# A change to a kernel

A Trainium2 kernel in raw Bass for eight cores. Each change is traced through the code before it is run; then its result is given, and at the end why.

## The inputs

From the reference program:

~~~python
D_MODEL = 1024
BATCH = 16
SEQ = 2048
DEPTH = 2
A_GROUPS = 8
A_GROUP_DIM = D_MODEL // 16
A_DIM = A_GROUPS * A_GROUP_DIM
B_GROUPS = 8
B_GROUP_DIM = D_MODEL // 16
B_DIM = B_GROUPS * B_GROUP_DIM
MIX_DIM = A_DIM + B_DIM
IN_EVEN = 2 * A_DIM + 3 * B_DIM
A_CONV_WIDTH = 31
B_CONV_WIDTH = 3
CHUNK = 128
C_GROUPS = 8
C_GROUP_DIM = D_MODEL // 8
C_DIM = C_GROUPS * C_GROUP_DIM
D_FF = 4 * D_MODEL
N_EVEN = (DEPTH + 1) // 2
N_ODD = DEPTH // 2
RMS_EPS = 1e-6
LN_EPS = 1e-5
kernel_name = "hybrid_conformer_shortconv_gmlp_trunk"
def setup_inputs(seed: int = 0) -> dict:
    key = jax.random.key(seed)
    ks = iter(jax.random.split(key, 32))
    def nrm(shape, scale):
        return jax.random.normal(next(ks), shape, jnp.float32) * scale
    def gain(shape):
        return 1.0 + nrm(shape, 0.02)
    d = D_MODEL
    return {
        "x": nrm((BATCH, SEQ, d), 1.0),
        "ev_norm_g": gain((N_EVEN, d)),
        "ev_w_in": nrm((N_EVEN, d, IN_EVEN), d ** -0.5),
        "ev_conv_a_w": nrm((N_EVEN, A_CONV_WIDTH, A_DIM), A_CONV_WIDTH ** -0.5),
        "ev_conv_a_b": nrm((N_EVEN, A_DIM), 0.02),
        "ev_ln_a_g": gain((N_EVEN, A_DIM)),
        "ev_ln_a_b": nrm((N_EVEN, A_DIM), 0.02),
        "ev_conv_b_w": nrm((N_EVEN, B_CONV_WIDTH, B_DIM), B_CONV_WIDTH ** -0.5),
        "ev_w_out": nrm((N_EVEN, MIX_DIM, d), MIX_DIM ** -0.5),
        "od_norm_g": gain((N_ODD, d)),
        "od_w_in": nrm((N_ODD, d, 2 * C_DIM), d ** -0.5),
        "od_b_in": nrm((N_ODD, 2 * C_DIM), 0.02),
        "od_ln_v_g": gain((N_ODD, C_DIM)),
        "od_ln_v_b": nrm((N_ODD, C_DIM), 0.02),
        "od_w_s": nrm((N_ODD, C_GROUPS, CHUNK, CHUNK), CHUNK ** -0.5),
        "od_b_s": gain((N_ODD, C_GROUPS, CHUNK)),
        "od_w_out": nrm((N_ODD, C_DIM, d), C_DIM ** -0.5),
        "mlp_norm_g": gain((DEPTH, d)),
        "mlp_w1": nrm((DEPTH, d, D_FF), d ** -0.5),
        "mlp_w2": nrm((DEPTH, D_FF, d), D_FF ** -0.5),
        "final_norm_g": gain((d,)),
    }
~~~

## The kernel

This version passes the check below. Parts that the changes do not touch are left out, as marked.

~~~python
import contextlib
from collections import namedtuple
import numpy as np
import concourse.bass as bass
import concourse.mybir as mybir
from concourse.bass_utils import run_bass_kernel_spmd
F32 = mybir.dt.float32
BF16 = mybir.dt.bfloat16
AF = mybir.ActivationFunctionType
ALU = mybir.AluOpType
NCORES = 8
TOK = 4096
T = 1024
NTB = 8
NSLOT = 5
N_MT = 4
RMS_EPS = 1e-6
LN_EPS = 1e-5
SM_G = 0
SM_CB = 40
SM_BU = 52
SM_LNGV = 60
SM_LNBV = 68
SM_CAB = 76
SM_LNG = 92
SM_LNB = 108
SM_N = 124
class Signal:
    def __init__(self, sem, step, known):
        self.sem, self.step, self.known = sem, step, known
        self.n = 0
        self.at = {}
        self.seen = {}
    def done(self, key):
        self.n += self.step
        self.at[key] = self.n
        return self.step
    def __getitem__(self, key):
        return self.known.get(key, 1)
    def last(self, keys):
        return max(keys, key=lambda k: self[k])
    def news(self, who, key):
        if self.seen.get(who, 0) >= self[key]:
            return False
        self.seen[who] = self[key]
        return True
Step = namedtuple("Step", "do key bank piece buf col", defaults=(None, None, None, None))
UNIQUE = ([("ev_in", c) for c in range(5)] + [("ev_out", d) for d in range(2)]
# ... lines 49 to 52 left out
def mlp_pieces(L):
    r = []
    for fq in range(4):
        r += [("w1", L, 2 * fq), ("w1", L, 2 * fq + 1), ("w2", L, fq, 0), ("w2", L, fq, 1)]
    return r
def all_pieces():
    r = list(IN0)
    for mt in range(N_MT):
        r += [("ev_out", d) for d in range(2)] + mlp_pieces(0)
        r += [("od_in", c) for c in (2, 3, 0, 1)] + [("od_out", d) for d in range(2)]
        if mt + 1 < N_MT:
            r += IN0
        r += mlp_pieces(1)
    return r
PIECES = all_pieces()
def fin_in_place(mt, hf, c):
    return (mt, hf) == (N_MT - 1, 0) and c >= 4
class Order:
    def __init__(self):
        self.steps = []
        self.turn = 0
        self.held = set()
        self.used = 0
        self.loaded = 0
        self.slot = {}
        self.n_sig = 0
        self.n_r = 0
        self.whole()
    def add(self, do, *key, **f):
        self.steps.append(Step(do, (do,) + key, **f))
    def bank(self):
        while True:
            b = self.turn % 8
            self.turn += 1
            if b not in self.held:
                return b
    def take(self, n):
        self.used += n
        return list(range(self.used - n, self.used))
    def load(self, slot, old):
        i = self.loaded
        if i < len(PIECES):
            self.loaded += 1
            self.slot[i] = slot
            self.add("w_in", i, piece=i, buf=slot, col=old)
    def release(self, i):
        self.load(self.slot[i], i)
    def sq(self, n, mt, hf, pr):
        self.add("sq", n, mt, hf, pr)
    def acc(self, n, mt, hf, pr):
        self.add("acc", n, mt, hf, pr)
    def sums(self, n, mt, hf):
        self.add("ss", n, mt, hf, bank=self.bank())
    def rows(self, n, mt, hf, cs=range(8)):
        for c in cs:
            self.add("xw", n, mt, hf, c)
    def fin(self, mt, hf):
        for c in range(8):
            self.add("fin", mt, hf, c, buf=c // 2)
    def squares(self, n, mt, hf, pr):
        self.sq(n, mt, hf, pr)
        if n == 4:
            for c in (2 * pr, 2 * pr + 1):
                if not fin_in_place(mt, hf, c):
                    self.add("yg", mt, hf, c)
# ... lines 118 to 177 left out
        mt = N_MT - 1
# ... lines 179 to 205 left out
    def gated(self, do, mt, m, hf, ps, pv):
        bs = self.bank()
        bv = self.bank()
        self.add(do, mt, m, hf, bank=(bs, bv), piece=(ps, pv), buf=self.n_sig % 2)
        self.n_sig += 1
# ... lines 211 to 214 left out
        for hf in range(2):
# ... lines 216 to 228 left out
    def free_gates(self):
        for p in self.gates:
            self.release(p)
    def free_in(self):
        for p in (self.pc, self.pbv, self.pbg):
            self.release(p)
    def b_gates(self, mt, m):
        self.add("c_halo", mt, m)
        for hf in range(2):
            self.gated("cv", mt, m, hf, self.pc, self.pbv)
        self.add("c_halo_out", mt, m)
    def b_in(self, mt, m):
        self.b_gates(mt, m)
        self.add("taps", mt, m)
    def b_out(self, mt, m):
        for hf in range(2):
            self.add("bg", mt, m, hf, bank=self.bank(), piece=self.pbg)
    def b_branch(self, mt, m):
        self.b_in(mt, m)
        self.b_out(mt, m)
    def conv(self, mt, m, pr):
        self.add("conv", mt, m, pr, bank=self.bank(), buf=m if mt == 0 else 0)
    def load_cw(self, mt, m):
        self.add("cw_in", mt, m, buf=m if mt == 0 else 0)
    def ln_sums(self, mt):
        b = self.bank()
        self.add("ln_mm", mt, bank=b)
        self.add("ln_var", mt, bank=b)
    def norm_silu(self, mt, m):
        self.add("ln_norm", mt, m)
        self.silu(mt, m)
    def silu(self, mt, m):
        for i in range(4):
            self.add("silu", mt, 4 * m + i)
    def out(self, mt, first):
        p2 = self.take(2)
# ... lines 265 to 270 left out
        for hf in range(2):
# ... lines 272 to 276 left out
                n += 1
                self.summed(1, mt, hf, d)
                for go in first.get(n, ()):
                    go()
                if hf == 1 and d % 4 == 3:
                    self.release(p2[d // 4])
    def alone(self, mt):
        self.glu(mt, {1: [lambda: self.sq(0, 0, 1, 0), lambda: self.sq(0, 0, 1, 1), lambda: self.acc(0, 0, 1, 1)],
                      2: [lambda: self.sq(0, 0, 1, 2), lambda: self.acc(0, 0, 1, 2), lambda: self.sq(0, 0, 1, 3), lambda: self.acc(0, 0, 1, 3)],
                      3: [lambda: self.sums(0, 0, 1), lambda: self.rows(0, 0, 1)]})
        def conv(m):
            self.conv(mt, m, 0)
            self.conv(mt, m, 1)
        conv(0)
        self.free_gates()
        conv(1)
        self.b_gates(mt, 0)
        self.add("taps", mt, 0)
        conv(2)
        conv(3)
        self.b_gates(mt, 1)
        self.ln_sums(mt)
        self.norm_silu(mt, 0)
        self.add("taps", mt, 1)
        self.b_out(mt, 0)
        self.quadrants(mt, 0)
        self.add("ln_norm", mt, 1)
        self.b_gates(mt, 2)
        self.silu(mt, 1)
        self.b_out(mt, 1)
        self.add("ln_norm", mt, 2)
        self.quadrants(mt, 1)
        self.add("taps", mt, 2)
        self.b_gates(mt, 3)
        self.add("ln_norm", mt, 3)
        self.silu(mt, 2)
        self.quadrants(mt, 2)
        self.silu(mt, 3)
        self.b_out(mt, 2)
        self.add("taps", mt, 3)
        self.b_out(mt, 3)
        self.quadrants(mt, 3)
        self.free_in()
    def quadrants(self, mt, m):
        for g in range(4 * m, 4 * m + 4):
            self.add("to_mixT", mt, g)
    def ahead(self, mt):
        self.glu(mt, {1: [lambda: self.acc(3, mt - 1, 1, 3)], 4: [lambda: self.sums(3, mt - 1, 1)]})
        self.free_gates()
        self.load_cw(mt, 0)
        for m in range(4):
            self.b_branch(mt, m)
        self.free_in()
    def behind(self, mt, side):
        def at(k, fn, *a, **f):
            side.setdefault(k, []).append(lambda: fn(*a, **f))
        for m in range(4):
            fq, t0 = m // 2, (2, 14)[m % 2]
            at((fq, 1, t0), self.conv, mt, m, 0)
            at((fq, 1, t0 + 2), self.conv, mt, m, 1)
            if m < 3:
                at((fq, 1, t0 + 2), self.load_cw, mt, m + 1)
        at((2, 0, 6), self.ln_sums, mt)
        for m in range(4):
            at((2, 0, 9 + 2 * m), self.add, "ln_norm", mt, m)
        for g in range(16):
            at((2, 1, 1 + g), self.add, "silu", mt, g)
        at((2, 1, 16), self.add, "to_mix", mt)
        for m in range(4):
# ... lines 346 to 351 left out
        def u():
            c, hf = uq.pop(0)
            self.add("u", mt, c, hf, bank=self.bank(), piece=up[c // 4])
            if hf == 1 and c % 4 == 3:
                self.release(up[c // 4])
        def sp(tb):
            self.add("sp", mt, tb, bank=(self.bank(), self.bank()), buf=tb % 3)
        def y(tb):
            self.add("y", mt, tb, buf=tb % 3)
# ... lines 361 to 387 left out
        for hf in range(2):
# ... lines 389 to 422 left out
        for mt in range(N_MT):
# ... lines 424 to 426 left out
            def at(k, fn, *a):
                side.setdefault(k, []).append(lambda: fn(*a))
# ... lines 429 to 456 left out
ORDER = Order().steps
def build_program(known=None):
# ... lines 459 to 461 left out
    dram = lambda n, s, k="ExternalInput", dt=F32: nc.dram_tensor(n, s, dt, kind=k).ap()
# ... lines 463 to 469 left out
    with contextlib.ExitStack() as es:
        sb = lambda name, shape, dt=F32: es.enter_context(nc.sbuf_tensor(name, shape, dt))
# ... lines 472 to 487 left out
        ARENA = 97536
        arena = sb("arena", [128, ARENA // 4])
        banks = [es.enter_context(nc.psum_tensor(f"bank{i}", [128, 512], F32)) for i in range(8)]
        def place(off, n, dt=F32):
            nb = n * (2 if dt == BF16 else 4)
            assert off % 4 == 0 and nb % 4 == 0 and off + nb <= ARENA, (off, nb)
            ap = arena[:, off // 4:(off + nb) // 4]
            return ap.bitcast(BF16) if dt == BF16 else ap
        xnT = cols_f[:].bitcast(BF16).rearrange("p (m t) -> p m t", m=8)
        CW, XO, MO, AO = 38912, 48128, 56576, 72960
        hid = [place(16384 * i, 8 * T, BF16).rearrange("p (m t) -> p m t", m=8) for i in range(2)]
        rbuf = [place(32768 + 2048 * i, 512) for i in range(3)]
        cw = [ap.rearrange("p (i q n) -> p i q n", i=4, q=9)
              for ap in (place(CW, 4608, BF16), place(20512, 4608, BF16), cols_f[:, 0:2304].bitcast(BF16), place(MO, 4608, BF16))]
        cc = [place(4096 * i, 1024).rearrange("p (s n) -> p s n", s=4) for i in range(2)]
        sig = [place(8192 + 2048 * i, 512) for i in range(2)]
        cgP = [place(12288 + 4112 * i, 1028).rearrange("p (s n) -> p s n", s=4) for i in range(2)]
        X = place(XO, 16 * 264, BF16).rearrange("p (g n) -> p g n", g=16)
        sgate = place(XO, 4096, BF16).rearrange("p (i m n) -> p i m n", i=4, m=4)
        mixT = place(MO, 8192, BF16).rearrange("p (m t) -> p m t", m=8)
        aP = place(AO, 4096, BF16).rearrange("p (m s n) -> p m s n", m=4, s=4)
        a_conv = place(AO, 4096).rearrange("p (g n) -> p g n", g=16)
        a_alt = [ap.rearrange("p (g n) -> p g n", g=4) for ap in (cols_f[:, 2304:3328], place(34336, 1024))]
        mixA = place(AO, 4096, BF16).rearrange("p (s m n) -> p s m n", s=4, m=4)
        sqb = [[acc[:, i, :].rearrange("p (b n) -> p b n", b=2) for i in range(2)],
               [sqt[i][:, 1, :].rearrange("p (b n) -> p b n", b=2) for i in range(2)]]
        part = sqt[0][:, 0, :]
        ln_alone = [rs[:, 0, 0:256], rs[:, 0, 256:512], rs[:, 1, 0:256]]
        ln_beside = [place(93440 + 1024 * i, 256) for i in range(3)]
        rsm = place(77056, 1024).rearrange("p (f t) -> p f t", f=2)
        xs = [cols_f[:].rearrange("p (c t) -> p c t", c=8), place(0, 8 * 512).rearrange("p (c t) -> p c t", c=8)]
        tsum = sqt[1][:, 0, :].rearrange("p (g n) -> p g n", g=2)
        xn0 = place(81152, 8 * T, BF16).rearrange("p (m t) -> p m t", m=8)
        obuf = [place(81152 + 4096 * i, 1024).rearrange("p (c t) -> p c t", c=2) for i in range(4)]
        zq = cols_f[:].rearrange("p (z r c n) -> p z r c n", z=2, r=4, c=2)
        stage = place(CW, 8 * 512).rearrange("p (c t) -> p c t", c=8)
        uT = place(0, 8 * T, BF16).rearrange("p (m t) -> p m t", m=8)
        yT = place(16384, 8 * T, BF16).rearrange("p (m t) -> p m t", m=8)
        vhat = place(32768, 8 * 1024, BF16).rearrange("p (b c) -> p b c", b=8)
        svb = [place(49152 + 4096 * i, 1024).rearrange("p (g t) -> p g t", g=8) for i in range(3)]
        vbuf = [place(61440 + 4096 * i, 1024) for i in range(2)]
        vtmp = [place(69632 + 2048 * i, 512) for i in range(2)]
        b_v = place(73728, 1024)
        ws_f = place(MO, 1024).rearrange("p (g t) -> p g t", g=8)
        bs_bc = place(MO + 4096, 1024).rearrange("p (g t) -> p g t", g=8)
        ws_t = place(MO + 8192, 512).rearrange("p (g t) -> p g t", g=4)
        ws_n = place(MO + 10240, 1024, BF16)
        ones_f = place(MO + 12288, 128)
        signals = {}
        def signal(name, step=1):
            signals[name] = Signal(es.enter_context(nc.semaphore(name)), step, known.get(name, {}))
            return signals[name]
# ... lines 540 to 547 left out
        laida = signal("laida")
        silus = signal("silus")
        ygained = signal("ygained")
        scaled = signal("scaled")
# ... lines 552 to 563 left out
        gated = signal("gated")
        laid = signal("laid")
        suma = signal("suma")
        lned = signal("lned")
        vsum = signal("vsum")
        vstat = signal("vstat")
        sved = signal("sved")
        ended = signal("ended")
        blked = signal("blked")
        biased = signal("biased")
        summedp = signal("summedp")
        haloed = signal("haloed")
        centred = signal("centred")
        sumq = signal("sumq")
        ys = signal("ys")
        ready = signal("ready")
        vroot = signal("vroot")
        x_in = [[signal(f"x_in{i}_{p}", 16) for p in range(4)] for i in range(2)]
        st_in = signal("st_in", 16)
        w_in = [signal(f"w_in{i}", 16) for i in range(NSLOT)]
        wq_in = [[signal(f"wq_in{i}_{m}", 16) for m in range(4)] for i in range(2)]
        cw_in = [signal(f"cw_in{i}", 16) for i in range(4)]
        x_at = [signal(f"x_at{i}", 16) for i in range(2)]
        mix_at = signal("mix_at", 16)
        sm_in = signal("sm_in", 16)
        ws_in = signal("ws_in", 16)
        bs_in = signal("bs_in", 16)
        ws_out = signal("ws_out", 16)
        wsT_in = signal("wsT_in", 16)
        bv_in = signal("bv_in", 16)
        xs_in = [signal(f"xs_in{i}", 16) for i in range(2)]
        y_out = [signal(f"y_out{i}", 16) for i in range(4)]
        def a_rows(mt, g, n=1):
            return a_alt[g // 4 - 2][:, g % 4:g % 4 + n, :] if mt == 0 and g >= 8 else a_conv[:, g:g + n, :]
        def ln_rows(mt):
            return ln_beside if mt else ln_alone
        def factors(n, hf):
            return rsm[:, hf, :] if n == 1 else rs[:, hf, :]
        def cols(hf):
            return slice(hf * 512, (hf + 1) * 512)
        def h_done(n, mt, hf, pr):
            d = 2 * pr + 1
            return (("out", mt, hf, d), ("w2", 0, mt, 3, hf, d), ("od", mt, hf, d), ("w2", 1, mt, 3, hf, d))[n - 1]
        def quarter(qt):
            return slice(qt * 256, (qt + 1) * 256)
        def half_cols(ap, hf):
            return ap.rearrange("p s (b n) -> p s b n", n=32)[:, :, 4 * hf:4 * hf + 4, :]
        def by_phase(ap):
            return ap.rearrange("p (b s n) -> p s b n", b=4, s=4)
        def tensor_program(pe):
            held = {}
            last = {}
            def claim(b):
                if b in held:
                    sig_, k = held[b]
                    if sig_.news("pe", k):
                        pe.wait_ge(sig_.sem, sig_[k])
            def weights(i, k, m=None):
                last[i] = k
                if i < 2:
                    if wq_in[i][m].news("pe", i):
                        pe.wait_ge(wq_in[i][m].sem, wq_in[i][m][i])
                elif w_in[slot_of[i]].news("pe", i):
                    pe.wait_ge(w_in[slot_of[i]].sem, w_in[slot_of[i]][i])
                return ring[slot_of[i]]
            def columns_normed(n, mt, hf, c):
                if n in (1, 3):
                    if scaled.news("pe", ("xg", n, mt, hf, c)):
                        pe.wait_ge(scaled.sem, scaled["xg", n, mt, hf, c])
                elif normed.news("pe", ("xw", n, mt, hf, c)):
                    pe.wait_ge(normed.sem, normed["xw", n, mt, hf, c])
            def by_feature(i, k, m, b, src, hf, kcs=range(8), start=True, stop=True, n=None, mt=None, at=None, into=slice(None)):
                w = weights(i, k, m).rearrange("p (m k n) -> p m k n", m=4, k=8)
                if start:
                    claim(b)
                for kc in kcs:
                    if n is not None:
                        columns_normed(n, mt, hf, kc)
                    r = pe.matmul(banks[b][:, into], lhsT=w[:, m, kc, :], rhs=src[:, kc, at or cols(hf)],
                                  start=start and kc == kcs[0], stop=stop and kc == kcs[-1])
                r.then_inc(filled.sem, filled.done(k))
            for s in ORDER:
# ... lines 646 to 661 left out
                elif do == "w2":
                    _, L, mt, fq, hf, d = k
                    hk = hidden.last([("w1", L, mt, fq, hf, c) for c in range(8)])
                    if hidden.news("pe", hk):
                        pe.wait_ge(hidden.sem, hidden[hk])
                    by_feature(s.piece, k, d % 4, b, hid[fq % 2], hf)
                    held[b] = (hsum, k)
                elif do == "w2q":
                    _, qt, d = k
                    hk = hidden.last([("w1", 1, N_MT - 1, 3, 1, c) for c in range(8)])
                    if hidden.news("pe", hk):
                        pe.wait_ge(hidden.sem, hidden[hk])
# ... lines 674 to 718 left out
                            r = pe.matmul(banks[b[hb]][:, j * 128:(j + 1) * 128], lhsT=vhat[:, tb, g * 128:(g + 1) * 128],
                                          rhs=wsT_bf[:, g, :], start=True, stop=True)
                        r.then_inc(filled.sem, filled.done(k + (hb,)))
                        held[b[hb]] = (sved, k + (hb,))
                elif do == "od":
                    _, mt, hf, d = k
                    yk = ys.last([("y", mt, tb) for tb in range(4 * hf, 4 * hf + 4)])
                    if ys.news("pe", yk):
                        pe.wait_ge(ys.sem, ys[yk])
                    by_feature(s.piece, k, d % 4, b, yT, hf)
                    held[b] = (hsum, k)
                elif do in ("out_b", "out"):
                    _, mt, hf, d = k
                    if do == "out_b" or s.buf == "all":
                        gk = gated.last([("bg", mt, m, hf) for m in range(4)])
                        if gated.news("pe", gk):
                            pe.wait_ge(gated.sem, gated[gk])
                    if do == "out":
                        if mt:
                            lk = laid.last([("reorder", mt, m, h_) for m in range(4) for h_ in range(hf + 1)])
                            if laid.news("pe", lk):
                                pe.wait_ge(laid.sem, laid[lk])
                        else:
                            lk = ("to_mixT", 0, 15)
                            if laid.news("pe", lk):
                                pe.wait_ge(laid.sem, laid[lk])
                            if laida.news("pe", ("to_mixT", 0, 15)):
                                pe.wait_ge(laida.sem, laida["to_mixT", 0, 15])
                    kcs = range(4, 8) if do == "out_b" else range(8) if s.buf == "all" else range(4)
                    by_feature(s.piece, k, d % 4, b, mixT, hf, kcs, s.buf != "rest", s.buf != "open")
                    held[b] = (hsum, k)
                elif do == "conv":
                    _, mt, m, pr = k
                    if haloed.news("pe", ("x_halo", mt)):
                        pe.wait_ge(haloed.sem, haloed["x_halo", mt])
                    if mt == 0:
                        if pr == 0:
                            pe.wait_ge(xlaid.sem, xlaid["to_X", mt, m])
                            pe.wait_ge(xlaida.sem, xlaida["to_X", mt, m])
                    elif x_at[m // 2].news("pe", ("to_x", mt, m // 2)):
                        pe.wait_ge(x_at[m // 2].sem, x_at[m // 2]["to_x", mt, m // 2])
                    if cw_in[s.buf].news("pe", ("cw_in", mt, m)):
                        pe.wait_ge(cw_in[s.buf].sem, cw_in[s.buf]["cw_in", mt, m])
                    claim(b)
                    for gi in range(2):
                        i = pr * 2 + gi
                        for q in range(9):
# ... lines 766 to 778 left out
                elif do == "spatial_b":
# ... lines 780 to 785 left out
                    held[b] = (biased, k + ("t",))
            for i, k in last.items():
                filled.at["piece", i] = filled.at[k]
        def scalar_program(act):
# ... lines 790 to 793 left out
            for s in ORDER:
                do, k, b = s.do, s.key, s.bank
                if do == "sq":
# ... lines 797 to 810 left out
                    else:
# ... lines 812 to 816 left out
                        sq_into[pr % 2] = (summedp if n == 0 and mt > 0 else summed, ("acc", n, mt, hf, pr))
                    part_ = src[:, 2 * pr:2 * pr + 2, :] if src is stage else src[:, 2 * pr:2 * pr + 2, cols(hf)]
                    act.activation(out=dst, in_=part_, func=AF.Square).then_inc(squared.sem, squared.done(k))
                elif do == "ss":
# ... lines 821 to 834 left out
                    if n == 1 and hf == 0:
                        if mt:
                            act.wait_ge(laid.sem, laid["reorder", mt, 3, 1])
                    f = factors(n, hf)
                    act.wait_ge(filled.sem, filled[k])
# ... lines 840 to 863 left out
                elif do == "yg":
                    _, mt, hf, c = k
                    act.wait_ge(squared.sem, squared["sq", 4, mt, hf, c // 2])
                    act.activation(out=h[:, c, cols(hf)], in_=h[:, c, cols(hf)], func=AF.Copy,
                                   scale=sm[:, SM_G + 32 + c:SM_G + 33 + c]).then_inc(ygained.sem, ygained.done(k))
                elif do == "xg":
# ... lines 870 to 872 left out
                    act.wait_ge(hsum.sem, hsum[("out" if n == 1 else "od"), mt, hf, c])
                    act.activation(out=xnT[:, c, cols(hf)], in_=h[:, c, cols(hf)], func=AF.Copy,
                                   scale=sm[:, SM_G + 8 * n + c:SM_G + 8 * n + c + 1]).then_inc(scaled.sem, scaled.done(k))
                elif do in ("glu", "cv"):
# ... lines 877 to 909 left out
                elif do == "ln_var":
# ... lines 911 to 914 left out
                    act.activation(out=ln_v, in_=ln_v, func=AF.Exp, scale=-0.5).then_inc(lnroot.sem, lnroot.done(k))
                elif do == "silu":
                    _, mt, g = k
                    if lned.news("act", ("ln_norm", mt, g // 4)):
                        act.wait_ge(lned.sem, lned["ln_norm", mt, g // 4])
                    if g == 0:
                        act.wait_ge(haloed.sem, haloed["x_halo_out", mt])
                    act.activation(out=sgate[:, g % 4, g // 4, :], in_=a_rows(mt, g)[:, 0, :], func=AF.Silu, bias=sm[:, SM_LNB + g:SM_LNB + g + 1],
                                   scale=sm[:, SM_LNG + g:SM_LNG + g + 1]).then_inc(silus.sem, silus.done(k))
                elif do == "w1":
                    _, L, mt, fq, hf, c = k
                    if fq == 0 and hf == 0 and c == 0:
                        mk = mt if L == 0 else mt + 1
                        if mk < N_MT:
                            act.wait_ge(gated.sem, gated["bg", mk, 3, 1])
                            act.wait_ge(haloed.sem, haloed["c_halo_out", mk, 3])
                    act.wait_ge(relus.sem, relus[k])
                    act.activation(out=hid[fq % 2][:, c, cols(hf)], in_=rbuf[s.buf], func=AF.Square).then_inc(hidden.sem, hidden.done(k))
                elif do == "to_mixT":
                    _, mt, g = k
                    if silus.news("act", ("silu", mt, 4 * (g // 4) + 3)):
                        act.wait_ge(silus.sem, silus["silu", mt, 4 * (g // 4) + 3])
                    i, m = g % 4, g // 4
                    for q in (2, 3):
                        act.activation(out=mixT[32 * i:32 * i + 32, m, :].rearrange("p (b s n) -> p b s n", b=8, s=4)[:, :, q, :],
                                       in_=sgate[32 * q:32 * q + 32, i, m, :].rearrange("p (b n) -> p b n", b=8),
                                       func=AF.Copy).then_inc(laida.sem, laida.done(k))
                elif do == "v":
                    _, mt, tb, d = k
                    act.wait_ge(vsum.sem, vsum[k])
                    if tb >= 2 and d == 0:
                        act.wait_ge(vhats.sem, vhats["v_hat", mt, tb - 2])
                    if mt == 0 and tb == 0 and d == 0:
                        act.wait_ge(ws_out.sem, ws_out["ws"])
                    act.activation(out=vbuf[tb % 2][:, d * 512:(d + 1) * 512], in_=vtmp[d], func=AF.Gelu,
                                   accum_out=st[:, s.col + d:s.col + d + 1]).then_inc(geluv.sem, geluv.done(k))
                elif do == "v_sq":
                    _, mt, tb = k
                    c = s.col
                    act.wait_ge(geluv.sem, geluv["v", mt, tb, 1])
                    if tb == 0 and mt:
                        act.wait_ge(mix_at.sem, mix_at["to_mix", mt])
                    elif tb == 0:
                        act.wait_ge(laid.sem, laid[("to_mixT", 0, 15)])
                        act.wait_ge(laida.sem, laida["to_mixT", mt, 15])
                    act.activation(out=vhat[:, tb, :], in_=vbuf[tb % 2], func=AF.Square, scale=1.0 / 32,
                                   accum_out=st[:, c + 2:c + 3]).then_inc(vsq.sem, vsq.done(k))
                elif do == "v_hat":
                    _, mt, tb = k
                    c = s.col
                    act.wait_ge(vstat.sem, vstat["v_stat", mt, tb, 6])
                    act.wait_ge(vsq.sem, vsq["v_sq", mt, tb])
                    act.activation(out=vhat[:, tb, :], in_=vbuf[tb % 2], func=AF.Identity, bias=st[:, c + 6:c + 7],
                                   scale=st[:, c + 5:c + 6]).then_inc(vhats.sem, vhats.done(k))
                elif do == "u":
                    _, mt, c, hf = k
                    act.wait_ge(filled.sem, filled[k])
                    act.activation(out=uT[:, c, cols(hf)], in_=banks[b][:], func=AF.Gelu,
                                   bias=sm[:, SM_BU + c:SM_BU + c + 1], scale=1.0).then_inc(gelus.sem, gelus.done(k))
        def vector_program(dve):
            relu_keys = []
            for s in ORDER:
                do, k, b = s.do, s.key, s.bank
                if do == "consts":
                    dve.memset(mean1[:], 1.0 / 1024).then_inc(blked.sem, blked.done("mean1"))
                    dve.memset(eps[:], RMS_EPS).then_inc(blked.sem, blked.done("eps"))
                    dve.memset(blk[:], 0.0).then_inc(blked.sem, blked.done("zero"))
# ... lines 982 to 996 left out
                elif do == "xw":
# ... lines 998 to 1003 left out
                    if rooted.news("dve", ("ss", n, mt, hf)):
                        dve.wait_ge(rooted.sem, rooted["ss", n, mt, hf])
                    src = stage[:, c, :] if n == 0 and mt > 0 else h[:, c, cols(hf)]
                    dst = xn0 if n == 0 else xnT
                    dve.scalar_tensor_tensor(out=dst[:, c, cols(hf)], in0=src, scalar=sm[:, SM_G + 8 * n + c:SM_G + 8 * n + c + 1],
                                             in1=factors(n, hf), op0=ALU.mult, op1=ALU.mult).then_inc(normed.sem, normed.done(k))
                elif do == "w1":
# ... lines 1011 to 1020 left out
                elif do in ("out", "out_b", "w2", "od"):
# ... lines 1022 to 1030 left out
                    else:
# ... lines 1032 to 1035 left out
                        if mt:
                            if xs_in[hf].news("dve", ("xs_in", mt, hf)):
                                dve.wait_ge(xs_in[hf].sem, xs_in[hf]["xs_in", mt, hf])
                            dve.wait_ge(ended.sem, ended["fin", mt - 1, hf, d])
                            dve.tensor_tensor(out=h[:, d, cols(hf)], in0=banks[b][:], in1=xs[hf][:, d, :],
                                              op=ALU.add).then_inc(hsum.sem, hsum.done(k))
                            continue
                    if before is not None and hsum.news("dve", before):
                        dve.wait_ge(hsum.sem, hsum[before])
                    dve.tensor_tensor(out=h[:, d, cols(hf)], in0=banks[b][:], in1=h[:, d, cols(hf)],
                                      op=ALU.add).then_inc(hsum.sem, hsum.done(k))
                elif do == "glu":
                    _, mt, m, hf = k
                    dve.wait_ge(filled.sem, filled[k])
                    dve.wait_ge(gate.sem, gate[k])
                    dve.tensor_tensor(out=half_cols(aP[:, m], hf), in0=by_phase(banks[b[1]][:]), in1=by_phase(sig[s.buf]),
                                      op=ALU.mult).then_inc(glued.sem, glued.done(k))
                elif do == "cv":
# ... lines 1054 to 1056 left out
                    if m >= 2 and hf == 0:
                        dve.wait_ge(haloed.sem, haloed["c_halo_out", mt, m - 2])
                        dve.wait_ge(tapped.sem, tapped["taps", mt, m - 2, 4])
                    dve.tensor_tensor(out=half_cols(cgP[m % 2][:, :, 1:257], hf), in0=by_phase(banks[b[1]][:]), in1=by_phase(sig[s.buf]),
                                      op=ALU.mult).then_inc(glued.sem, glued.done(k))
                elif do == "taps":
# ... lines 1063 to 1065 left out
                    dve.wait_ge(glued.sem, glued["cv", mt, m, 1])
                    dve.wait_ge(haloed.sem, haloed["c_halo", mt, m])
                    if m >= 2:
                        dve.wait_ge(gated.sem, gated["bg", mt, m - 2, 1])
                    dve.tensor_scalar(out=o3, in0=cg[:, :, 1:257], scalar1=wc(2), scalar2=None,
                                      op0=ALU.mult).then_inc(tapped.sem, tapped.done(k + (0,)))
                    for n, (so, si, cs, t) in enumerate(((slice(1, 4), slice(0, 3), slice(1, 257), 1), (slice(0, 1), slice(3, 4), slice(0, 256), 1),
                                                         (slice(2, 4), slice(0, 2), slice(1, 257), 0), (slice(0, 2), slice(2, 4), slice(0, 256), 0))):
                        dve.wait_ge(tapped.sem, tapped[k + (n,)])
                        dve.scalar_tensor_tensor(out=o3[:, so, :], in0=cg[:, si, cs], scalar=wc(t), in1=o3[:, so, :],
                                                 op0=ALU.mult, op1=ALU.add).then_inc(tapped.sem, tapped.done(k + (n + 1,)))
                elif do == "bg":
                    _, mt, m, hf = k
                    dve.wait_ge(filled.sem, filled[k])
                    if tapped.news("dve", ("taps", mt, m, 4)):
                        dve.wait_ge(tapped.sem, tapped["taps", mt, m, 4])
                    dve.tensor_tensor(out=by_phase(mixT[:, 4 + m, cols(hf)]), in0=by_phase(banks[b][:]),
                                      in1=half_cols(cc[m % 2], hf), op=ALU.mult).then_inc(gated.sem, gated.done(k))
                elif do == "to_mixT":
                    _, mt, g = k
                    if silus.news("dve", ("silu", mt, 4 * (g // 4) + 3)):
                        dve.wait_ge(silus.sem, silus["silu", mt, 4 * (g // 4) + 3])
                    i, m = g % 4, g // 4
                    for q in (0, 1):
                        dve.tensor_copy(out=mixT[32 * i:32 * i + 32, m, :].rearrange("p (b s n) -> p b s n", b=8, s=4)[:, :, q, :],
                                        in_=sgate[32 * q:32 * q + 32, i, m, :].rearrange("p (b n) -> p b n", b=8)).then_inc(laid.sem, laid.done(k))
                elif do == "to_X":
                    _, mt, m = k
                    dve.wait_ge(glued.sem, glued["glu", mt, m, 1])
                    for i in range(4):
                        for q in range(3):
                            dve.tensor_copy(out=X[32 * q:32 * q + 32, 4 * m + i, 8:264],
                                            in_=aP[32 * i:32 * i + 32, m, q, :]).then_inc(xlaid.sem, xlaid.done(k))
                elif do == "reorder":
                    _, mt, m, hf = k
                    if m == 0 and hf == 0:
                        dve.wait_ge(mix_at.sem, mix_at["to_mix", mt])
                    dve.tensor_copy(out=by_phase(mixT[:, m, cols(hf)]),
                                    in_=half_cols(mixA[:, :, m], hf)).then_inc(laid.sem, laid.done(k))
                elif do == "conv" and k[3] == 1:
                    _, mt, m, pr = k
                    dve.wait_ge(conved.sem, conved[k])
                    if m:
                        dve.wait_ge(suma.sem, suma["conv", mt, m - 1, 1])
                    dve.tensor_tensor(out=tsum, in0=a_rows(mt, 4 * m, 2), in1=a_rows(mt, 4 * m + 2, 2),
                                      op=ALU.add).then_inc(suma.sem, suma.done(k + ("t",)))
                    dve.wait_ge(suma.sem, suma[k + ("t",)])
                    if m:
                        dve.tensor_tensor(out=tsum[:, 0, :], in0=tsum[:, 0, :], in1=tsum[:, 1, :],
                                          op=ALU.add).then_inc(suma.sem, suma.done(k + ("u",)))
# ... lines 1116 to 1118 left out
                elif do == "ln_var":
# ... lines 1120 to 1126 left out
                    dve.scalar_tensor_tensor(out=ln_v, in0=banks[b][:, 256:512], scalar=LN_EPS, in1=ln_m2,
                                             op0=ALU.add, op1=ALU.subtract).then_inc(lned.sem, lned.done(k))
                elif do == "ln_norm":
                    _, mt, m = k
                    a = a_rows(mt, 4 * m, 4)
# ... lines 1132 to 1179 left out
                elif do == "sp":
# ... lines 1181 to 1183 left out
                    if tb == 0:
                        if mt:
                            dve.wait_ge(mix_at.sem, mix_at["to_mix", mt])
                        else:
                            dve.wait_ge(laida.sem, laida["to_mixT", mt, 15])
                    if tb >= 3:
                        dve.wait_ge(ys.sem, ys["y", mt, tb - 3])
# ... lines 1191 to 1222 left out
                elif do == "fin" and fin_in_place(*k[1:]):
# ... lines 1224 to 1226 left out
                    if hsum.news("dve", ("w2", 1, mt, 3, hf, c)):
                        dve.wait_ge(hsum.sem, hsum["w2", 1, mt, 3, hf, c])
                    dve.scalar_tensor_tensor(out=h[:, c, cols(hf)], in0=h[:, c, cols(hf)], scalar=sm[:, SM_G + 32 + c:SM_G + 33 + c],
                                             in1=rs[:, hf, :], op0=ALU.mult, op1=ALU.mult).then_inc(finished.sem, finished.done(k))
        def pool_program(pool):
            for s in ORDER:
# ... lines 1233 to 1257 left out
                            pool.wait_ge(filled.sem, filled["sp", mt - 1, 7, 1])
# ... lines 1259 to 1278 left out
                            pool.wait_ge(filled.sem, filled["sp", mt - 1, 7, 1])
# ... lines 1280 to 1328 left out
                elif do == "fin" and not fin_in_place(*k[1:]):
                    _, mt, hf, c = k
                    if hf == 0 and c == 0 and mt + 1 < N_MT:
                        pool.wait_ge(silus.sem, silus["silu", mt + 1, 15])
                    if c % 2 == 0 and (hf or mt):
                        before = ("fin", mt, 0, c + 1) if hf else ("fin", mt - 1, 1, c + 1)
# ... lines 1335 to 1337 left out
                    if ygained.news("pool", ("yg", mt, hf, c)):
                        pool.wait_ge(ygained.sem, ygained["yg", mt, hf, c])
                    pool.tensor_tensor(out=obuf[s.buf][:, c % 2, :], in0=h[:, c, cols(hf)], in1=rs[:, hf, :],
                                       op=ALU.mult).then_inc(ended.sem, ended.done(k))
                elif do == "v_stat":
# ... lines 1343 to 1347 left out
                elif do == "y":
                    _, mt, tb = k
                    uk = gelus.last([("u", mt, c, tb // 4) for c in range(8)])
                    if gelus.news("pool", uk):
                        pool.wait_ge(gelus.sem, gelus[uk])
                    for hb in range(2):
                        pool.wait_ge(sved.sem, sved["sp", mt, tb, hb])
                        pool.tensor_tensor(out=yT[:, hb * 4:hb * 4 + 4, tb * 128:(tb + 1) * 128], in0=svb[s.buf][:, hb * 4:hb * 4 + 4, :],
                                           in1=uT[:, hb * 4:hb * 4 + 4, tb * 128:(tb + 1) * 128], op=ALU.mult).then_inc(ys.sem, ys.done(k))
        def sync_program(sp):
            for s in ORDER:
                do, k, b = s.do, s.key, s.bank
                if do == "x_in":
                    _, mt, hf, pr = k
                    sp.dma_start(out=h[:, 2 * pr:2 * pr + 2, cols(hf)], in_=x[mt, hf, :, 2 * pr:2 * pr + 2, :]).then_inc(x_in[hf][pr].sem, x_in[hf][pr].done(k))
                elif do == "sm_in":
                    sp.dma_start(out=sm[:], in_=smallp).then_inc(sm_in.sem, sm_in.done("sm"))
                elif do == "spatial_in":
                    sp.wait_ge(filled.sem, filled["out", 0, 1, 7])
                    sp.dma_start(out=ws_f, in_=bigc[:, 1024:2048].rearrange("p (g t) -> p g t", g=8)).then_inc(ws_in.sem, ws_in.done("ws"))
                    sp.dma_start(out=bs_bc, in_=bigc[:, 2048:3072].rearrange("p (g t) -> p g t", g=8)).then_inc(bs_in.sem, bs_in.done("bs"))
                elif do == "spatial_w":
                    sp.wait_ge(ready.sem, ready["ws_n"])
                    sp.dma_start(out=ws_scr, in_=ws_n).then_inc(ws_out.sem, ws_out.done("ws"))
                    sp.wait_ge(ws_out.sem, ws_out["ws"])
                    for q in range(4):
                        sp.dma_start(out=wsT_bf[32 * q:32 * q + 32].rearrange("p g t -> p (g t)"),
                                     in_=ws_scr.rearrange("(n s) f -> s n f", s=4)[q]).then_inc(wsT_in.sem, wsT_in.done("wsT"))
                elif do == "to_x":
                    _, mt, pr = k
                    if pr == 0:
                        sp.wait_ge(filled.sem, filled["sp", mt - 1, 7, 1])
                        sp.wait_ge(ys.sem, ys["y", mt - 1, 7])
                        sp.wait_ge(normed.sem, normed["xw", 0, mt, 1, 7])
                    sp.wait_ge(glued.sem, glued["glu", mt, 2 * pr + 1, 1])
                    for n in range(16):
                        i, q = n // 4, n % 4
                        sp.dma_start(out=X[32 * q:32 * q + 32].rearrange("p (m i) n -> p m i n", i=4)[:, 2 * pr:2 * pr + 2, i, 8:264],
                                     in_=aP[32 * i:32 * i + 32, 2 * pr:2 * pr + 2, q, :]).then_inc(x_at[pr].sem, x_at[pr].done(k))
                elif do == "to_mix":
                    mt = k[1]
                    sp.wait_ge(silus.sem, silus["silu", mt, 15])
                    for n in range(16):
                        sp.dma_start(out=mixA[32 * (n // 4):32 * (n // 4) + 32, n % 4],
                                     in_=sgate[32 * (n % 4):32 * (n % 4) + 32, n // 4]).then_inc(mix_at.sem, mix_at.done(k))
                elif do == "stage_in":
                    _, mt, hf = k
                    if hf == 0:
                        sp.wait_ge(filled.sem, filled["conv", mt - 1, 3, 1])
                        sp.wait_ge(haloed.sem, haloed["x_halo_out", mt - 1])
                        if mt == 1:
                            sp.wait_ge(laid.sem, laid[("to_mixT", 0, 15)])
                            sp.wait_ge(laida.sem, laida["to_mixT", 0, 15])
                        else:
                            sp.wait_ge(mix_at.sem, mix_at["to_mix", mt - 1])
                    else:
                        sp.wait_ge(normed.sem, normed["xw", 0, mt, 0, 7])
                    sp.dma_start(out=stage, in_=x[mt, hf]).then_inc(st_in.sem, st_in.done(k))
                elif do == "bv_in":
                    mt = k[1]
                    sp.wait_ge(relus.sem, relus["w1", 0, mt, 3, 1, 7])
                    sp.dma_start(out=b_v, in_=bigc[:, 0:1024]).then_inc(bv_in.sem, bv_in.done(k))
                elif do == "xs_in":
                    _, mt, hf = k
                    if hf == 0:
                        sp.wait_ge(filled.sem, filled["w1", 1, mt - 1, 3, 1, 7])
                    else:
                        sp.wait_ge(filled.sem, filled["w2", 1, mt - 1, 2, 1, 7])
                    sp.dma_start(out=xs[hf], in_=x[mt, hf]).then_inc(xs_in[hf].sem, xs_in[hf].done(k))
                elif do == "fin" and k[3] % 2 == 1:
                    _, mt, hf, c = k
                    if not fin_in_place(mt, hf, c):
                        sp.wait_ge(ended.sem, ended[k])
                        src = obuf[s.buf]
                    else:
                        sp.wait_ge(finished.sem, finished[k])
                        src = h[:, c - 1:c + 1, cols(hf)]
                    sp.dma_start(out=y[mt, hf, :, c - 1:c + 1, :], in_=src).then_inc(y_out[s.buf].sem, y_out[s.buf].done(k))
                elif do == "zfin" and k[2] % 2 == 1:
# ... lines 1427 to 1441 left out
def _pos():
    p = np.arange(128)
    return 4 * (p % 32) + p // 32
def _pack_inputs(inp):
    pc = lambda v, n: np.asarray(v, np.float32).reshape(n, 128).T
    qc = lambda v: np.tile(np.asarray(v, np.float32).reshape(16, 32).T, (4, 1))
# ... lines 1448 to 1489 left out
_CACHE = {}
def _prog():
    if "nc" not in _CACHE:
        _CACHE["nc"] = build_program()[0]
    return _CACHE["nc"]
# ... lines 1495 to 1508 left out
~~~

## The check

Each version is built for the chip and then run in the instruction-level simulator with its race detector on. The run must end, and the outputs must be finite and agree with the reference within bounds. A version can fail by a data race, a semaphore race, a deadlock, NaN or inf, wrong values, a read of memory that it has not written, or a refusal by the build. The simulator fills memory that was never written with NaN and refuses most reads of bytes that still belong to an earlier tile.

## Change 1, to the kernel above

~~~diff
--- before.py
+++ after.py
@@ -297,25 +297,26 @@
         self.b_gates(mt, 1)
         self.ln_sums(mt)
         self.norm_silu(mt, 0)
+        self.add("to_mix0", mt, 0)
         self.add("taps", mt, 1)
         self.b_out(mt, 0)
-        self.quadrants(mt, 0)
-        self.add("ln_norm", mt, 1)
+        self.norm_silu(mt, 1)
+        self.add("to_mix0", mt, 1)
         self.b_gates(mt, 2)
-        self.silu(mt, 1)
         self.b_out(mt, 1)
-        self.add("ln_norm", mt, 2)
-        self.quadrants(mt, 1)
+        self.norm_silu(mt, 2)
+        self.quadrants(mt, 2)
         self.add("taps", mt, 2)
         self.b_gates(mt, 3)
-        self.add("ln_norm", mt, 3)
-        self.silu(mt, 2)
-        self.quadrants(mt, 2)
-        self.silu(mt, 3)
+        self.norm_silu(mt, 3)
+        self.quadrants(mt, 3)
         self.b_out(mt, 2)
+        for hf in range(2):
+            self.add("reorder0", mt, 0, hf)
         self.add("taps", mt, 3)
         self.b_out(mt, 3)
-        self.quadrants(mt, 3)
+        for hf in range(2):
+            self.add("reorder0", mt, 1, hf)
         self.free_in()
     def quadrants(self, mt, m):
         for g in range(4 * m, 4 * m + 4):
@@ -509,6 +510,7 @@
         a_conv = place(AO, 4096).rearrange("p (g n) -> p g n", g=16)
         a_alt = [ap.rearrange("p (g n) -> p g n", g=4) for ap in (cols_f[:, 2304:3328], place(34336, 1024))]
         mixA = place(AO, 4096, BF16).rearrange("p (s m n) -> p s m n", s=4, m=4)
+        mixA0 = place(20512, 2048, BF16).rearrange("p (m s n) -> p m s n", m=2, s=4)
         sqb = [[acc[:, i, :].rearrange("p (b n) -> p b n", b=2) for i in range(2)],
                [sqt[i][:, 1, :].rearrange("p (b n) -> p b n", b=2) for i in range(2)]]
         part = sqt[0][:, 0, :]
@@ -585,6 +587,7 @@
         cw_in = [signal(f"cw_in{i}", 16) for i in range(4)]
         x_at = [signal(f"x_at{i}", 16) for i in range(2)]
         mix_at = signal("mix_at", 16)
+        mix0_at = signal("mix0_at", 16)
         sm_in = signal("sm_in", 16)
         ws_in = signal("ws_in", 16)
         bs_in = signal("bs_in", 16)
@@ -739,7 +742,7 @@
                             if laid.news("pe", lk):
                                 pe.wait_ge(laid.sem, laid[lk])
                         else:
-                            lk = ("to_mixT", 0, 15)
+                            lk = laid.last([("to_mixT", 0, 15), ("reorder0", 0, 1, 1)])
                             if laid.news("pe", lk):
                                 pe.wait_ge(laid.sem, laid[lk])
                             if laida.news("pe", ("to_mixT", 0, 15)):
@@ -935,7 +938,7 @@
                     if silus.news("act", ("silu", mt, 4 * (g // 4) + 3)):
                         act.wait_ge(silus.sem, silus["silu", mt, 4 * (g // 4) + 3])
                     i, m = g % 4, g // 4
-                    for q in (2, 3):
+                    for q in (1, 2, 3):
                         act.activation(out=mixT[32 * i:32 * i + 32, m, :].rearrange("p (b s n) -> p b s n", b=8, s=4)[:, :, q, :],
                                        in_=sgate[32 * q:32 * q + 32, i, m, :].rearrange("p (b n) -> p b n", b=8),
                                        func=AF.Copy).then_inc(laida.sem, laida.done(k))
@@ -955,7 +958,7 @@
                     if tb == 0 and mt:
                         act.wait_ge(mix_at.sem, mix_at["to_mix", mt])
                     elif tb == 0:
-                        act.wait_ge(laid.sem, laid[("to_mixT", 0, 15)])
+                        act.wait_ge(laid.sem, laid[laid.last([("to_mixT", 0, 15), ("reorder0", 0, 1, 1)])])
                         act.wait_ge(laida.sem, laida["to_mixT", mt, 15])
                     act.activation(out=vhat[:, tb, :], in_=vbuf[tb % 2], func=AF.Square, scale=1.0 / 32,
                                    accum_out=st[:, c + 2:c + 3]).then_inc(vsq.sem, vsq.done(k))
@@ -1086,9 +1089,15 @@
                     if silus.news("dve", ("silu", mt, 4 * (g // 4) + 3)):
                         dve.wait_ge(silus.sem, silus["silu", mt, 4 * (g // 4) + 3])
                     i, m = g % 4, g // 4
-                    for q in (0, 1):
+                    for q in (0,):
                         dve.tensor_copy(out=mixT[32 * i:32 * i + 32, m, :].rearrange("p (b s n) -> p b s n", b=8, s=4)[:, :, q, :],
                                         in_=sgate[32 * q:32 * q + 32, i, m, :].rearrange("p (b n) -> p b n", b=8)).then_inc(laid.sem, laid.done(k))
+                elif do == "reorder0":
+                    _, mt, m, hf = k
+                    if hf == 0:
+                        dve.wait_ge(mix0_at.sem, mix0_at["to_mix0", mt, m])
+                    dve.tensor_copy(out=by_phase(mixT[:, m, cols(hf)]),
+                                    in_=half_cols(mixA0[:, m], hf)).then_inc(laid.sem, laid.done(k))
                 elif do == "to_X":
                     _, mt, m = k
                     dve.wait_ge(glued.sem, glued["glu", mt, m, 1])
@@ -1384,6 +1393,12 @@
                         i, q = n // 4, n % 4
                         sp.dma_start(out=X[32 * q:32 * q + 32].rearrange("p (m i) n -> p m i n", i=4)[:, 2 * pr:2 * pr + 2, i, 8:264],
                                      in_=aP[32 * i:32 * i + 32, 2 * pr:2 * pr + 2, q, :]).then_inc(x_at[pr].sem, x_at[pr].done(k))
+                elif do == "to_mix0":
+                    _, mt, m = k
+                    sp.wait_ge(silus.sem, silus["silu", mt, 4 * m + 3])
+                    for n in range(16):
+                        sp.dma_start(out=mixA0[32 * (n // 4):32 * (n // 4) + 32, m, n % 4],
+                                     in_=sgate[32 * (n % 4):32 * (n % 4) + 32, n // 4, m]).then_inc(mix0_at.sem, mix0_at.done(k))
                 elif do == "to_mix":
                     mt = k[1]
                     sp.wait_ge(silus.sem, silus["silu", mt, 15])
@@ -1396,7 +1411,7 @@
                         sp.wait_ge(filled.sem, filled["conv", mt - 1, 3, 1])
                         sp.wait_ge(haloed.sem, haloed["x_halo_out", mt - 1])
                         if mt == 1:
-                            sp.wait_ge(laid.sem, laid[("to_mixT", 0, 15)])
+                            sp.wait_ge(laid.sem, laid[laid.last([("to_mixT", 0, 15), ("reorder0", 0, 1, 1)])])
                             sp.wait_ge(laida.sem, laida["to_mixT", 0, 15])
                         else:
                             sp.wait_ge(mix_at.sem, mix_at["to_mix", mt - 1])
~~~

### Trace

1. Hunks in order.
 - `alone`: `to_mix0` is added for m=0 and m=1 after their silus, `quadrants` for m=0,1 go, the ln_norm/silu order changes, and `reorder0` is added for m=0,1.
 - `mixA0` is new: bytes 20512 to 24608 of the arena, shape [128, 2, 4, 256] BF16.
 - `mix0_at` is a new DMA signal with step 16.
 - The PE `out` wait takes the later of `to_mixT` 15 and `reorder0` (0,1,1).
 - ACT `to_mixT` does q=1,2,3; DVE does q=0.
 - ACT `v_sq` and SP `stage_in` get the same later laid key.
 - DVE `reorder0` reads `mixA0` and writes mixT rows 0 and 1.
 - SP `to_mix0` issues 16 DMAs per m from `sgate` to `mixA0`.

2. Shapes. `mixA0[32*(n//4):..., m, n%4]` is [32,256], and `sgate[32*(n%4):..., n//4, m]` is [32,256]. With i=n//4 and q=n%4 this is the map of the passing `to_mix`, `mixA[32i.., q, m]` from `sgate[32q.., i, m]`, for one m. 2*4*256 = 2048 elements, 4096 bytes, a multiple of 4. For n=0: partitions 0-31 to 0-31; n=6: i=1, q=2, partitions 64-95 into 32-63; n=15: 96-127 into 96-127. All 128 partitions and four phases are covered.

3. Does `reorder0` lay the columns as `to_mixT` did? `reorder0` pairs `by_phase(mixT[:, m, cols(hf)])` with `half_cols(mixA0[:, m], hf)`, where `mixA0[:, m]` is [128,4,256]. `glu` pairs the same two views the other way on entry (`half_cols(aP[:, m], hf)` from `by_phase(bank)`), and the convolution and silu keep the phase layout, so the pair undoes itself back to the original columns. `reorder` does exactly this for mt>0. The values agree.

4. What else owns 20512..24608? `cgP` ends at 12288+4112+4112 = 20512, adjacent and not overlapping. `cw[1]` starts at 20512 and is read by `conv` m=1. The first `to_mix0` waits `silus["silu", 0, 3]`; silu waits `lned`, which follows `ln_var` after `ln_mm`. Those sums take in every m through `suma`, whose additions wait `conved[k]`. So conv 1 has finished with `cw[1]`. Later users are `hid[1]` and `yT`. The hid[1] write comes through a w1 chain that starts after `out`, and `out` waits for the last `reorder0`; the bytes have been read by then.

5. Are the reads of `sgate` by the new DMAs finished before it is reused? `stage` (38912..55296), `vhat` and `svb` overlap `sgate` at 48128..56320. `stage_in` and `v_sq` wait for laid at the later key. On DVE the order is `to_mixT` 8..11, 12..15, `reorder0` m=0, m=1, so the maximum is `reorder0` (0,1,1). That op follows a wait for `mix0_at` of m=1, at the total of both batches. DVE `sp` runs after it in DVE order. These places are closed by that full count.

6. Moved work. ACT `to_mixT` at q=1 reads sgate partitions 32-63 and writes 32i, a form legal at q=2,3. DVE does q=0 once per g, so each `laid` key still ends with its own count. Removed m=0,1 keys are not waited for in printed lines; `("to_mixT", 0, 15)` survives. `norm_silu(mt, 1)` before `b_gates(mt, 2)` waits only for ln values already available, and `reorder0` waits only for DMAs whose source silus precede it, so no cycle is seen.

7. Semaphore counts. `done` adds 16 per DMA: m=0 ends at 16*16 = 256, m=1 at 512. `reorder0` m=0, hf=0 waits `mix0_at >= 256`; m=1 waits 512. Question: can the 256 be met without all of m=0's DMAs having landed?

8. Between the two batches SP executes `sp.wait_ge(silus.sem, silus["silu", mt, 4 * m + 3])` with m=1, that is silu 7. Silu 7 depends on `ln_norm` m=1 and on ACT order; none of that waits on `mix0_at`. The first `mix0_at` wait of any engine is in `reorder0` m=0, which comes in DVE order after `ln_norm` 1, 2 and 3 and after `to_mixT` 8..15. `to_mixT` 15 needs silu 15, so the second batch can long since have been issued.

9. So at the 256 wait up to 32 DMAs are in flight on one semaphore. Suppose one m=0 DMA is late, with 15*16 = 240 posted by its fellows, and the m=1 DMAs post 16: the count is 256 and DVE passes, reading a `mixA0[:, 0]` slot that has not been written. The Trainium skill's page on DMA: Bandwidth & Descriptors says completion is not FIFO per issuing engine, and that two DMAs in flight sharing a semaphore let the later one's completions fill an earlier wait; it asks for one semaphore per in-flight slot. Being issued on one SP queue therefore does not save this.

10. Does the code avoid this elsewhere? `x_at` is two semaphores, one for each `pr`, for the same kind of paired batches, and `cw_in`, `w_in`, `wq_in`, `y_out` are split by slot. `mix_at` has one batch per mt, drained before the next. `mix0_at` is the single new signal carrying two undrained batches with an intermediate wait.

11. Could the later wait for 512 excuse it? No: `reorder0` m=0 runs before it, and its 256 wait is the only thing that orders its reads after the m=0 DMAs. The m=1 wait is sound, since 512 needs every increment.

12. Left-out parts: `out`, `whole`, `pool_program`, `kernel` and part of `sync_program` are partly unseen; nothing in them can add a wait between the two printed `to_mix0` bodies' issue unless a step lay between them in `alone`, which is printed: `taps` 1, `b_out` 0 and `norm_silu` 1, none of them awaiting `mix0_at`.

13. Weighing: layout, space and reuse come out sound. The fault is the 256 wait on `mix0_at`, which increments of the m=1 batch can satisfy. The unordered read of `mixA0` that follows is a consequence, and actual timing in the simulator may leave the values right. The forecast is that the detector reports a semaphore race at `reorder0` m=0, ahead of any data race.

Verdict before the run: it fails with a semaphore race (chance of passing: 8 in 100).

### Result

The version failed with a semaphore race.

~~~text
SemaphoreRace: DVE (I-17966) waits for semaphore $170 mix0_at >= 256, which can be met by SP (I-24337) (incremented it to 16), SP (I-24338) (incremented it to 32), SP (I-24339) (incremented it to 48), SP (I-24340) (incremented it to 64), SP (I-24341) (incremented it to 80), SP (I-24342) (incremented it to 96), SP (I-24343) (incremented it to 112), SP (I-24344) (incremented it to 128), SP (I-24345) (incremented it to 144), SP (I-24346) (incremented it to 160), SP (I-24347) (incremented it to 176), SP (I-24348) (incremented it to 192), SP (I-24349) (incremented it to 208), SP (I-24350) (incremented it to 224), SP (I-24351) (incremented it to 240), SP (I-24352) (incremented it to 256) and also by SP (I-24354) (incremented it to 272), SP (I-24355) (incremented it to 288), SP (I-24356) (incremented it to 304), SP (I-24357) (incremented it to 320), SP (I-24358) (incremented it to 336), SP (I-2
~~~

## Trying a fix

Steps 7 to 9 of the trace found this fault. The message's DVE wait `mix0_at >= 256` is the one in `reorder0` for m=0; increments to 272 and beyond come from the m=1 batch. The message is cut. Each batch needs its own semaphore.

~~~diff
--- before.py
+++ after.py
@@ -588,5 +588,5 @@
         x_at = [signal(f"x_at{i}", 16) for i in range(2)]
         mix_at = signal("mix_at", 16)
-        mix0_at = signal("mix0_at", 16)
+        mix0_at = [signal(f"mix0_at{i}", 16) for i in range(2)]
         sm_in = signal("sm_in", 16)
         ws_in = signal("ws_in", 16)
@@ -1096,5 +1096,5 @@
                     _, mt, m, hf = k
                     if hf == 0:
-                        dve.wait_ge(mix0_at.sem, mix0_at["to_mix0", mt, m])
+                        dve.wait_ge(mix0_at[m].sem, mix0_at[m]["to_mix0", mt, m])
                     dve.tensor_copy(out=by_phase(mixT[:, m, cols(hf)]),
                                     in_=half_cols(mixA0[:, m], hf)).then_inc(laid.sem, laid.done(k))
@@ -1399,5 +1399,5 @@
                     for n in range(16):
                         sp.dma_start(out=mixA0[32 * (n // 4):32 * (n // 4) + 32, m, n % 4],
-                                     in_=sgate[32 * (n % 4):32 * (n % 4) + 32, n // 4, m]).then_inc(mix0_at.sem, mix0_at.done(k))
+                                     in_=sgate[32 * (n % 4):32 * (n % 4) + 32, n // 4, m]).then_inc(mix0_at[m].sem, mix0_at[m].done(k))
                 elif do == "to_mix":
                     mt = k[1]
~~~

Each semaphore now receives exactly 16 DMAs of 16, so its total is 256 and `reorder0` for either m waits for all of its own batch and nothing else. The cost is one more semaphore, one past the number that built. A second fault hidden behind the first, in the reuse of `sgate` or `mixA0`, remains possible, but both full waits precede every later DVE op, and `out`, `v_sq` and `stage_in` wait on `laid`. Chance of passing: 88 in 100.

The patched version passed the check.

The run confirms that the patched version, which was not run on a chip, passes the check. The patch cures the fault: each semaphore now gets 16 increments of 16, and each `reorder0` wait needs its own batch whole. Both batches may still be in flight together, and the change's DMA route is kept, at the price of one more semaphore.

## Why change 1 failed

The Trainium skill's page "DMA: Bandwidth & Descriptors" gives the deciding rule: where DMAs in flight share a semaphore, a later one's increments can fill a wait meant for an earlier one, so each in-flight slot needs its own. The 16 DMAs of one batch may share one, since the only wait is for their whole total. Before the change, ACT and DVE copies filled rows 0 and 1 of `mixT` for mt=0, each counted on `laida` or `laid`, and no DMA took part. By that page, the failing version would be exposed to stale reads on a chip (not run); the page reports such reads on trn2 in another program.

The trace in hindsight. Steps 7 to 9 decided it, and the message answers the question of step 7: the wait can be met without all of the first batch.

Step 5 holds: `reorder0` m=1 waits for 512, which needs all 32 increments; `v_sq` and `stage_in` wait for its laid key, and DVE `sp` comes after it in DVE order.

Step 12 holds too: SP follows the order of the steps, and the printed `alone` puts only `taps` 1, `b_out` 0 and `norm_silu` 1 between the two `to_mix0`.

The patched version keeps the layout and buffer reuse of steps 2 to 6 and passes, which removes those doubts for the simulator only.

To carry over. When a change puts several DMA batches on one semaphore and waits for an intermediate total, check that the later batch's increments are ordered after that wait or after the increments it counts, for example by awaiting the earlier batch before the next is issued, or that each batch in flight has its own semaphore.
